# A change to a kernel

A Trainium2 kernel in raw Bass. Each change is traced through the code before it is run; then its result is given, and at the end why.

## The inputs

From the reference program:

~~~python
D_MODEL = 1024
BATCH = 1
SEQ = 256
DEPTH = 2
HEAD_DIM = 64
ATTN_HEADS = 8
ATTN_WIDTH = ATTN_HEADS * HEAD_DIM
GLA_HEADS = 4
GLA_DK = 64
GLA_DV = 128
GLA_K_WIDTH = GLA_HEADS * GLA_DK
GLA_V_WIDTH = GLA_HEADS * GLA_DV
GLA_GATE_RANK = 16
GLA_TAU = 16.0
GLA_CHUNK = 64
MIX_WIDTH = ATTN_WIDTH + GLA_V_WIDTH
IN_WIDTH = 3 * ATTN_WIDTH + 2 * GLA_K_WIDTH + 2 * GLA_V_WIDTH + GLA_GATE_RANK
D_FF = -(-8 * D_MODEL // (3 * 256)) * 256
ROPE_THETA = 500000.0
ROPE_DIM = HEAD_DIM // 4
DILATED_PATTERNS = ((128, 1), (512, 4), (2048, 16))
N_PATTERNS = len(DILATED_PATTERNS)
N_KEYS = DILATED_PATTERNS[0][0] // DILATED_PATTERNS[0][1] + 1
Q_BLOCK = 128
RMS_EPS = 1e-6
F32 = jnp.float32
DEPTH_2 = 1
N_HEADS_FOX = 8
N_HEADS_MOBA = 8
FOX_WIDTH = N_HEADS_FOX * HEAD_DIM
MOBA_WIDTH = N_HEADS_MOBA * HEAD_DIM
MIX_WIDTH_2 = FOX_WIDTH + MOBA_WIDTH
IN_WIDTH_2 = 3 * FOX_WIDTH + 3 * MOBA_WIDTH + N_HEADS_FOX
MOBA_BLOCK = 256
MOBA_TOPK = 3
MOBA_Q_CHUNK = 64
TOP_K = 4
def setup_inputs(seed=0):
    out = dict(first_inputs(seed))
    for name, value in second_inputs(seed + 1).items():
        if name != "x":
            out[name + "_2"] = value
    return out
def setup_inputs(seed=0):
    import zlib
    import numpy as np
    out = dict(_drawn_inputs(seed))
    spreads = {}
    factors = {'b_ada_2': 4.525,
     'g_pre_mix_2': 6.004,
     'g_post_mix_2': 5.861,
     'b_forget_2': 8.0,
     'rel_bias_2': 3.91,
     'g_pre_ffn_2': 2.726,
     'g_post_ffn_2': 8.0,
     'b_router_2': 6.478,
     'b_gate_up_2': 8.0,
     'b_down_2': 52.876}
    for name, (base, spread) in spreads.items():
        noise = np.random.default_rng([zlib.crc32(name.encode()), seed]).standard_normal(out[name].shape)
        drawn = base * np.exp(spread * noise) if base else spread * noise
        out[name] = jnp.asarray(drawn.astype(out[name].dtype))
    for name, factor in factors.items():
        out[name] = (out[name] * factor).astype(out[name].dtype)
    return out
~~~

## The kernel

This version passes the check below. Parts that the changes do not touch are left out, as marked.

~~~python
import math
from contextlib import ExitStack
import concourse.bass as bass
import numpy as np
from concourse import mybir
P = 128
S = 256
T = S // P
D = 1024
KD = D // P
L = 2
HD = 64
AH = 8
# ... lines 14 to 19 left out
FB = F // P
# ... lines 21 to 27 left out
LEADS = 3, LEAD - 1
# ... lines 29 to 36 left out
ROPE = 16
# ... lines 38 to 40 left out
BANK = 512
# ... lines 42 to 46 left out
DN_BLOCKS = 3
# ... lines 48 to 73 left out
def constants():
# ... lines 75 to 77 left out
    half = ROPE // 2
# ... lines 79 to 94 left out
        to = slice(0, P) if t == 0 else slice(P, 3 * P)
# ... lines 96 to 127 left out
PER = dict(
    x_ready=2 * T, sq_post=2 * T, sq_pre=2 * T, rstd_post=2 * T, rstd_pre=2 * T, pre_ready=2 * T,
    sq_attn=1, sq_gla=1, rstd_attn=1, rstd_gla=1, mixed_ready=2, transposed_a=3, transposed_b=3,
    ht_act=6, ht_dve=6, gains_ready=1, post_gains=32, gate_weights=32,
    q_proj=1, q_raw=1, q_rot=1, q_ready=1, k_proj=1, k_raw=1, k_rot=1, k_ready=1,
# ... lines 133 to 142 left out
    dve_step=12, pool_step=2 + 4 * T,
# ... lines 144 to 158 left out
EXPERT_SLOTS = RING + len(SPARE_SLOT)
FIRST_UP, FIRST_DOWN = ((3, 4, 2, 5), (0, 1, 3, 4)), ((SPARE_SLOT[0], 2), (SPARE_SLOT[1], 5))
FIRST_LOADS = [sum(s == n for pair in FIRST_UP + FIRST_DOWN for s in pair) for n in range(EXPERT_SLOTS)]
EXPERT_RING = (0, 1, 3, 4, SPARE_SLOT[0], 2, SPARE_SLOT[1], 5)
def expert_slots():
    at, filled, groups, plan = 0, list(FIRST_LOADS), [[0] * EXPERT_SLOTS for _ in LEADS], {}
# ... lines 165 to 185 left out
GAINS = (("mix_pre_norm", 0, KD), ("attn_out_norm", KD, 4), ("gla_out_norm", KD + 4, 4), ("ffn_pre_norm", 2 * KD, KD))
NGAIN = L * 3 * KD
ROWS_2 = (("b_ada_2", NGAIN, 6 * KD), ("g_pre_mix_2", NGAIN + 6 * KD, KD), ("g_pre_ffn_2", NGAIN + 7 * KD, KD),
          ("c_2", NGAIN + 8 * KD, KD), ("gla_b_gate", NGAIN + 9 * KD, 2 * L))
NROWS = NGAIN + 9 * KD + 2 * L
def times(ap, axis, n):
    return ap.unsqueeze(axis).broadcast_to(tuple(ap.shape[:axis]) + (n,) + tuple(ap.shape[axis:]))
def program(nc, A, const, out):
    ctx = ExitStack()
    with ctx:
# ... lines 196 to 205 left out
        HT = sb("HT", [P, KD, S])
        ring = sb("ring", [P, RING, SLOT])
        K = sb("K", [P, NCONST])
# ... lines 209 to 217 left out
        gain_all = sb("gain_all", [P, NROWS])
        GC = sb("GC", [P, 3 * KD])
        BGATE = sb("BGATE", [P, 2])
# ... lines 221 to 223 left out
        eps, half = sb("eps", [P, 8]), sb("half", [P, 8])
# ... lines 225 to 227 left out
        modc = sb("modc", [P, L, 2 * KD])
        PA, PB, PC, PD = (pb(n) for n in ("PA", "PB", "PC", "PD"))
        def k_(name, rows=P):
# ... lines 231 to 252 left out
        INC_LAYER = [half_rows(ring_r[:, 5, 2 * D:3 * D]), ACTC[:, 4 * D // S:5 * D // S, :]]
        INC_BLOCK = [ACTC[:, 2 * D // S:3 * D // S, :], ACTC[:, 4 * D // S:5 * D // S, :]]
# ... lines 255 to 262 left out
        QF, KF, VF = (ar(0, 1024).rearrange("p (b s) -> p b s", s=S), ar(1024, 1024).rearrange("p (b s) -> p b s", s=S),
# ... lines 264 to 266 left out
        QB, KB, VB = (r5(0, 1024).rearrange("p (b s) -> p b s", s=S), r5(1024, 1024).rearrange("p (b s) -> p b s", s=S),
                      [r5(3072 + AW * t, AW) for t in range(T)])
        BIAS_B = gl(0, AH * 3 * P).rearrange("p (h n) -> p h n", h=AH)
        BIAS_F = gl(AH * 3 * P, AH * 3 * P).rearrange("p (h n) -> p h n", h=AH)
# ... lines 271 to 276 left out
        badac = gain_all[:, NGAIN:NGAIN + 6 * KD]
        gpre = gain_all[:, NGAIN + 6 * KD:NGAIN + 8 * KD].rearrange("p (n c) -> p n c", n=2)
        CROW, BGATE_ALL = gain_all[:, NGAIN + 8 * KD:NGAIN + 9 * KD], NGAIN + 9 * KD
        cols = sb("cols", [P, 4, KD])
# ... lines 281 to 320 left out
        S_ = {}
# ... lines 322 to 340 left out
        ident_loaded, const_loaded, x_loaded, gains_loaded, narrow_loaded = (
            sem(n) for n in ("ident_loaded", "const_loaded", "x_loaded", "gains_loaded", "narrow_loaded"))
        filled = sem("filled")
        gains_t, gains_kept = (sem(n) for n in ("gains_t", "gains_kept"))
        stored = sem("stored")
        def upto(name, l, k):
            return S_[name], l * PER[name] + k
# ... lines 348 to 375 left out
        def attention(h):
            n = h % AH
            q, k, val, bias, pair = (QF, KF, VF, BIAS_F, PC) if h < AH else (QB, KB, VB, BIAS_B, PB)
# ... lines 379 to 384 left out
        def layer_chunk(l, i):
            w = lambda name: A[name][bass.ds(l, 1), :, :].rearrange("l (c p) n -> p (l c) n", p=P)
            if i < IN_CHUNKS + OUT_CHUNKS:
                name, n = ("w_in", IN_ORDER[i]) if i < IN_CHUNKS else ("w_out", i - IN_CHUNKS)
                src, rows, width = w(name)[:, :, n * BANK:(n + 1) * BANK], KD, BANK
# ... lines 390 to 393 left out
            else:
                n = DN_BLOCKS * (i - IN_CHUNKS - OUT_CHUNKS - GU_CHUNKS)
                rows, width = min(DN_BLOCKS, FB - n), D
                src = w("w_down")[:, n:n + rows, :]
# ... lines 398 to 402 left out
        def _(sp):
# ... lines 404 to 419 left out
            for i in range(IN_CHUNKS + OUT_CHUNKS):
# ... lines 421 to 426 left out
                src = A[name][0].rearrange("(c p) n -> p c n", p=P)[:, :, n * BANK:(n + 1) * BANK]
                for h in range(2):
                    rows = slice(h * KD // 2, (h + 1) * KD // 2)
# ... lines 430 to 501 left out
        def _(pool):
            steps = [0]
            def inverse_rms(l, ev, a, b, squares, ready):
                pool.wait_ge(*squares)
                nc.gpsimd.tensor_tensor(st(1, ev, a, b), st(0, ev, a, b), eps[:, a:b], ALU.add) \
                    .then_inc(S_["pool_step"], 1)
# ... lines 508 to 518 stand in the diff
            pool.wait_ge(filled, 1)
# ... lines 520 to 533 stand in the diff
                               .rearrange("l (c p) n -> p (l c) n", p=P)).then_inc(S_["gate_weights"], 16)
                pool.dma_start(WGU[:, :], A["gla_w_gate_up"][bass.ds(l, 1), :, :].rearrange("l r n -> (l r) n")) \
                    .then_inc(S_["gate_weights"], 16)
                for n in range(LEVELS):
# ... lines 538 to 542 left out
                    nc.gpsimd.tensor_tensor(KE[:, n % 2], GKT, EDEC, ALU.mult).then_inc(S_["gla_ke"], 1)
# ... lines 544 to 574 left out
            for part in range(PARTS):
                rows = A["b_gate_up_2"][0].rearrange("e (u h n) -> h e u n", u=2, h=2)[part % 2]
# ... lines 577 to 583 left out
        def _(act):
# ... lines 585 to 587 left out
            for name, at, n in GAINS[:2]:
                act.dma_start(*gain_rows(name, at, n)).then_inc(gains_loaded, 16)
            for name, at, n in ROWS_2:
                act.dma_start(*column_rows(name, at, n)).then_inc(gains_loaded, 16)
            def square(src, t, ev, done):
                A_(JUNK[t], src, ACT.Square, scale=D ** -0.5, accum_out=st(0, ev, t, t + 1)).then_inc(S_[done], 1)
            def norms(l, n, rows_ready, post, pre):
                for t in range(T):
                    act.wait_ge(*rows_ready[t])
# ... lines 597 to 602 stand in the diff
            def fill_rows(l, t):
                act.wait_ge(*upto(("transposed_a", "transposed_b")[t], l, 3))
                for c in range(KD // 2):
                    rows, src = slice(t * P, (t + 1) * P), (PA, PB)[t][:, 0, c * P:(c + 1) * P]
                    if l is not L:
                        last = A_(HTC[:, c, rows], src, ACT.Copy, scale=GC[:, 2 * KD + c:2 * KD + c + 1])
                    else:
                        last = A_(HT[:, c, rows], src, ACT.Identity, scale=cols[:, 2, c:c + 1], bias=cols[:, 3, c:c + 1])
# ... lines 611 to 631 stand in the diff
                act.wait_ge(*chunk_loaded(l, i))
                if l is L:
                    if k >= 2:
                        act.wait_ge(*upto(*USED_2[IN_SPLIT_2[k - 2]]))
                elif k == 2:
                    act.wait_ge(*upto("v_proj", l, 1))
                elif k >= GU + 2:
                    name, count = USED[i - 2]
                    act.wait_ge(*upto(name, l, count))
                A_(to, w, ACT.Copy).then_inc(S_["w_coarse"], 1)
            def rows_coarse(l, n, parts):
                for half, to in enumerate(parts):
                    if half == 0:
                        act.wait_ge(*upto("ht_act", l, 2 * n + 2))
                        act.wait_ge(*upto("ht_dve", l, 2 * n + 2))
                    rows = KD // len(parts)
# ... lines 648 to 659 left out
            def decay(l, n):
# ... lines 661 to 666 left out
                A_(EDEC[:, :, :], DIFF[:, :, :], ACT.Exp, scale=-1.0 / TAU).then_inc(S_["gla_decay"], 1)
            act.wait_ge(x_loaded, 16)
            for t in range(T):
                square(X[:, t, :], t, PRE_MIX, "sq_pre")
# ... lines 671 to 678 stand in the diff
                A_(QRAW.rearrange("p b s -> p (b s)"), banks(PC), ACT.Copy).then_inc(S_["q_raw"], 1)
                coarse(l, 1)
                act.wait_ge(*upto("v_proj", l, 1))
                for t in range(T):
                    last = A_(V[t], PD[:, t, :], ACT.Copy)
# ... lines 684 to 686 left out
                A_(KRAW.rearrange("p b s -> p (b s)"), banks(PA), ACT.Copy).then_inc(S_["k_raw"], 1)
                act.wait_ge(*upto("gv_proj", l, 1))
                A_(GV[:, 0, :], PC[:, 0, :], ACT.Copy).then_inc(S_["gv_ready"], 1)
# ... lines 690 to 695 left out
                A_(DIFF[:, :, :], DIFF[:, :, :], ACT.Exp, scale=-1.0).then_inc(S_["z_step"], 1)
                act.wait_ge(*upto("z_step", l, 2))
                A_(DIFF[:, :, :], DIFF[:, :, :], ACT.Ln, bias=1.0).then_inc(S_["z_step"], 1)
# ... lines 699 to 701 left out
                A_(GKT.rearrange("p a s -> p (a s)"), PB[:, 1, :], ACT.Copy).then_inc(S_["gqk_ready"], 1)
                for h in range(AH):
# ... lines 704 to 710 left out
                    A_(prob[:, 2 + h % 2, :], PA[:, 0, 0:3 * P], ACT.Copy).then_inc(S_["probs_ready"], 1)
                    if h == 0:
                        act.wait_ge(*upto("gv_proj", l, 2))
                        A_(GV[:, 1, :], PA[:, 1, :], ACT.Copy).then_inc(S_["gv_ready"], 1)
                    if h == 3:
                        act.wait_ge(*upto("gr_proj", l, 1))
                        A_(GRS[:, 0, :], PA[:, 1, :], ACT.Copy).then_inc(S_["gr_ready"], 1)
# ... lines 718 to 722 left out
                for t in range(T):
                    last = A_(ar(AW * t, AW), XN[:, t, 0:AW], ACT.Square, scale=AW ** -0.5, accum_out=st(0, ATTN, t, t + 1))
# ... lines 725 to 734 stand in the diff
                fill_rows(l, T - 1)
                act.wait_ge(gains_kept, 1)
# ... lines 737 to 744 left out
                    coarse(l, GU + i + 2)
                hidden_coarse(l, GU_CHUNKS - 1)
# ... lines 747 to 755 stand in the diff
            def take(pair, done, n, q, k, val):
                if q is not None:
                    act.wait_ge(*upto("q_proj", L, n))
                    A_(q.rearrange("p b s -> p (b s)"), banks(pair), ACT.Copy, scale=-SCALE).then_inc(S_["q_ready"], 1)
                elif k is not None:
                    act.wait_ge(*upto("k_proj", L, n))
                    A_(k.rearrange("p b s -> p (b s)"), banks(pair), ACT.Copy).then_inc(S_["k_ready"], 1)
# ... lines 763 to 767 left out
            def take_flipped(n):
                act.wait_ge(flipped_done, n + 1)
                act.wait_ge(gates_biased, 1)
                A_(BIAS_B.rearrange("p h n -> p (h n)")[:, n * D:(n + 1) * D], banks(PD), ACT.Copy).then_inc(bias_b_ready, 1)
# ... lines 772 to 775 left out
            A_(LF[:, 1], LF[:, 1], ACT.Exp, scale=-1.0).then_inc(forget_step, 1)
            act.wait_ge(forget_step, 2)
            A_(LF[:, 1], LF[:, 1], ACT.Ln, bias=1.0).then_inc(forget_step, 1)
            act.wait_ge(dist_done, 1)
            A_(DIST, PD[0:AH, 0, :], ACT.Copy).then_inc(dist_copied, 1)
# ... lines 781 to 791 left out
            def take_half(b):
                act.wait_ge(*upto("k_proj", L, 2 + b))
                A_(KB[:, 2 * b:2 * b + 2, :].rearrange("p b s -> p (b s)"), PA[:, b, :], ACT.Copy).then_inc(S_["k_ready"], 1)
# ... lines 795 to 800 left out
            for h in range(2 * AH):
                if h + 1 < 2 * AH:
                    head_exp(h + 1)
                act.wait_ge(*upto("probs_t", L, h + 1))
# ... lines 805 to 811 stand in the diff
                act.wait_ge(*upto(("transposed_a", "transposed_b")[t], L, 4))
                A_(ROWS[:, t], banks((PC, PD)[t]).rearrange("p (c i r) -> p c r i", i=P, r=UP_ROWS), ACT.Copy)                     .then_inc(S_["ht_act"], 1)
            act.wait_ge(top_ready, 1)
            for t in range(T):
                A_(PROBS(t), TOP(t)[:, 0:TOPK], ACT.Exp, bias=TSUM(t, 0), accum_out=TSUM(t, 1))
            for t in range(T):
                last = A_(WEIGHT(t), LOG(t), ACT.Exp, bias=TSUM(t, 0))
            last.then_inc(top_exp, 1)
            act.wait_ge(*upto("ht_act", L, 4 + 2 * T))
# ... lines 821 to 824 left out
            A_(PARTED.rearrange("p u s -> p (u s)"), PB[:, 1, :], ACT.Copy).then_inc(zeroed_parted, 1)
            def take_rows(G):
                act.wait_ge(*pair_("gathered", G, 1))
                A_(XT[:, 0:KD // 2, :].rearrange("p c n -> p (c n)"), PA[:, 1, :], ACT.Copy).then_inc(S_["xt_act"], 1)
# ... lines 829 to 831 left out
            A_(BIAS[:, BANK:D], BIASES[:, BANK:D], ACT.Identity, bias=1.0).then_inc(bias_coarse, 1)
            mixed, same, late = pair_counts(act)
            with act.Fori(0, mixed + same + late) as G:
                act.wait_ge(*pair_("wt_t", G, 1))
                A_(WT, PB[:, 1, 0:S], ACT.Copy).then_inc(S_["wt_ready"], 1)
                for x in range(2):
# ... lines 838 to 840 left out
                    A_(SIG, (PA, PB)[x][:, 0, :], ACT.Sigmoid, scale=ALPHA).then_inc(S_["sig_ready"], 1)
# ... lines 842 to 847 left out
                A_(YP[:, 0:BANK], PA[:, 0, :], ACT.Copy).then_inc(S_["yp_act"], 1)
            norms(L, 1, [pair_("combined", mixed + same + late, t + 1) for t in range(T)], POST_FFN, None)
        @block.vector
        def _(dve):
            v = nc.vector
            steps = [0]
            def then(l, ins):
                ins.then_inc(S_["dve_step"], 1)
                steps[0] += 1
                dve.wait_ge(*upto("dve_step", l, steps[0]))
            def normed(l, n, ev, t):
                dve.wait_ge(*upto("rstd_pre", l, T * n + t + 1))
                v.tensor_scalar(XN[:, t, :], X[:, t, :], st(2, ev, t, t + 1), None, ALU.mult).then_inc(S_["pre_ready"], 1)
            def fill_rows(l, t):
                dve.wait_ge(*upto(("transposed_a", "transposed_b")[t], l, 3))
                for c in range(KD // 2, KD):
                    rows, src = slice(t * P, (t + 1) * P), (PA, PB)[t][:, 1, (c - KD // 2) * P:(c - KD // 2 + 1) * P]
# ... lines 865 to 870 left out
                last.then_inc(S_["ht_dve"], 1)
            def fill_fine(l, t):
                dve.wait_ge(*upto("ht_dve", l, 4 + t + 1))
                dve.wait_ge(*upto("ht_act", l, 4 + t + 1))
                for c in range(KD):
                    at = slice((c % 4) * P, (c % 4 + 1) * P)
# ... lines 877 to 880 left out
            def residual(l, n, post, pre):
                for t in range(T):
# ... lines 883 to 885 left out
                    then(l, v.tensor_tensor(XN[:, t, :], banks((PC, PD)[t]), POSTG[:, n, :], ALU.mult))
                    behind = t and n == 0
                    if behind and l is not L:
                        fill_rows(l, t - 1)
                    dve.wait_ge(*upto("rstd_post", l, T * n + t + 1))
                    v.scalar_tensor_tensor(X[:, t, :], XN[:, t, :], st(2, post, t, t + 1), X[:, t, :], ALU.mult, ALU.add) \
                        .then_inc(S_["x_ready"], 1)
                    if behind and l is L:
# ... lines 894 to 917 stand in the diff
                    rows = slice(half * KD // len(parts), (half + 1) * KD // len(parts))
                    last = v.tensor_tensor(rest[:, rows, :], HT[:, rows, :], rounding, ALU.subtract)
                last.then_inc(S_["ht_fine"], 1)
            def fine(l, k):
                _, w, rest, rounding = split(l, k)
                dve.wait_ge(*upto("w_coarse", l, k + 1))
                v.tensor_tensor(rest, w, rounding, ALU.subtract).then_inc(S_["w_fine"], 1)
            def modulation(l, some):
                for s in some:
# ... lines 927 to 931 left out
                    else:
                        dve.wait_ge(*upto("ada_used", l, s))
                        ins = v.scalar_tensor_tensor(acc, w, cc[:, kc:kc + 1], acc, ALU.mult, ALU.add)
# ... lines 935 to 940 left out
            def rope(l, raw, rot, cos, sin, tmp, add, ready):
                dve.wait_ge(const_loaded, 16)
                dve.wait_ge(*upto(ready[0] + "_raw", l, 1))
                v.tensor_tensor(tmp, raw, times(k_(cos), 1, 4), ALU.mult).then_inc(S_["dve_step"], 1)
                steps[0] += 1
                dve.wait_ge(*upto(ready[0] + "_rot", l, 1))
                dve.wait_ge(*upto("dve_step", l, steps[0]))
                then(l, v.tensor_tensor(raw, banks(rot).rearrange("p (b s) -> p b s", s=S), times(k_(sin), 1, 4),
                                        ALU.mult))
                add().then_inc(S_[ready], 1)
# ... lines 951 to 982 left out
            def scaled_q(l, n):
# ... lines 984 to 988 left out
                v.tensor_tensor(QE[:, n % 2], GQ, EDEC, ALU.mult).then_inc(S_["gla_qe"], 1)
# ... lines 990 to 1004 left out
            v.tensor_copy(gain_all[:, :], PD[:, 0, 0:NROWS]).then_inc(gains_kept, 1)
            dve.wait_ge(x_loaded, 16)
# ... lines 1007 to 1015 stand in the diff
                rope(l, QRAW, PB, "cos_q", "sin_q", QT, add_q, "q_ready")
                fine(l, 2)
# ... lines 1018 to 1050 left out
                attended(0, PC, 0).then_inc(S_["attn_out"], 1)
                dve.wait_ge(*upto("rstd_attn", l, 1))
                dve.wait_ge(*upto("attn_out", l, 1))
                for t in range(T):
                    last = v.tensor_scalar(XN[:, t, 0:AW], XN[:, t, 0:AW], st(2, ATTN, t, t + 1), None, ALU.mult)
                last.then_inc(S_["mixed_ready"], 1)
                dve.wait_ge(*upto("gla_square", l, 1))
                v.tensor_reduce(st(0, GLA, 0, T * GH), ar(1024, 1024).rearrange("p (g n) -> p g n", n=GDV), X_AXIS,
                                ALU.add).then_inc(S_["sq_gla"], 1)
                dve.wait_ge(*upto("gr_ready", l, 2))
# ... lines 1061 to 1074 stand in the diff
                fill_rows(l, T - 1)
                fill_fine(l, T - 1)
                fine(l, GU + 1)
                dve.wait_ge(*upto("c_silu", l, 1))
                for i in range(GU_CHUNKS):
# ... lines 1080 to 1082 left out
                    v.tensor_tensor(HID[:, i % 2], SG, gate_up_bank(i)[:, :, S:2 * S], ALU.mult).then_inc(S_["act_done"], 1)
# ... lines 1084 to 1089 left out
                    fine(l, GU + i + 2)
                    modulation(l, range(ADA_STEPS)[ADA_BUFFERS * i:ADA_BUFFERS * (i + 1)])
# ... lines 1092 to 1114 stand in the diff
            for n in range(2):
                last = v.tensor_tensor(GATES[n], GATES[n], ADAROWS[:, n * D:(n + 1) * D], ALU.add)
# ... lines 1117 to 1119 left out
            for n in range(2):
                last = v.tensor_tensor(POSTG[:, n, :], POSTG[:, n, :], GATES[n], ALU.mult)
# ... lines 1122 to 1124 left out
            v.tensor_tensor(LF[:, 0], PB[:, 0, 0:T * AH].rearrange("p (t h) -> p t h", t=T),
                            times(brow[:, NE:NE + AH], 1, T), ALU.add).then_inc(forget_in, 1)
# ... lines 1127 to 1146 left out
            for h in range(2 * AH):
# ... lines 1148 to 1151 left out
                elif h in (AH + 5, AH + 7):
                    last = attended(0, PC, 0, ((h - AH - 5) // 2,))
            last.then_inc(S_["mixed_ready"], 1)
# ... lines 1155 to 1161 stand in the diff
                for t in range(T):
                    last = v.tensor_tensor(SELG[:, t], times(k_("iota")[:, 1:1 + SLOTS], 1, 2),
# ... lines 1164 to 1166 left out
                for t in range(T):
                    last = v.tensor_tensor(WG[:, t], SELG[:, t], times(gate_of(t), 2, SLOTS), ALU.mult)
# ... lines 1169 to 1248 left out
            def select_biases(G):
                for x in range(2):
                    v.scalar_tensor_tensor(BIAS_OF[x], k_("expert").broadcast_to((P, P)), EXPERT_OF[:, bass.ds(2 * G + x, 1)], k_("bias_to"),
                                           ALU.is_equal, ALU.mult).then_inc(bias_chosen, 1)
            half = slice(P // 2, P)
# ... lines 1254 to 1258 left out
            def items_pair(G, used):
                for x in range(2):
# ... lines 1261 to 1264 left out
                    v.scalar_tensor_tensor(GATED, (PA, PB)[x][:, 0, :], LIMIT, XL, ALU.min, ALU.mult).then_inc(S_["gated"], 1)
# ... lines 1266 to 1268 left out
                    v.scalar_tensor_tensor(ACTV, SIG, SIG_LIMIT, GATED, ALU.min, ALU.mult).then_inc(S_["actv_ready"], 1)
# ... lines 1270 to 1275 left out
                v.tensor_copy(YP[:, BANK:D], PB[:, 0, :]).then_inc(S_["yp_dve"], 1)
# ... lines 1277 to 1289 left out
        def _(pe):
            mm = nc.tensor.matmul
            def keep_busy(bank, n):
                for _ in range(n):
                    mm(bank[:, 0:S], ident, K[:, 0:S], start=True, stop=True)
# ... lines 1295 to 1308 stand in the diff
                                           XN[:, t, c * P:(c + 1) * P], ident)
            def transpose_mixed(l, half):
                if half == 0 and l is not L:
                    pe.wait_ge(*upto("gr_ready", l, 2))
                pe.wait_ge(*upto("mixed_ready", l, half + 1))
                for t in range(T):
                    for c in range(half * KD // 2, (half + 1) * KD // 2):
                        last = transpose(t, c)
                last.then_inc(S_[("transposed_a", "transposed_b")[half]], 1)
            def transpose_rows(l, t):
                pe.wait_ge(*upto("pre_ready", l, T + t + 1))
# ... lines 1320 to 1323 left out
            def ht_ready(l, n, c):
                if c % 4 == 0:
                    pe.wait_ge(*upto("ht_act", l, 2 * n + c // 4 + 1))
                    pe.wait_ge(*upto("ht_dve", l, 2 * n + c // 4 + 1))
            def project_t(l, i, pair, done, blocks=range(4)):
                w = weights(l, i)
# ... lines 1330 to 1337 stand in the diff
            def project_t_split(l, k, pair, done, blocks=range(4)):
                pe.wait_ge(*upto("w_fine", l, k + 1))
                if k == 0:
                    pe.wait_ge(*upto("ht_fine", l, 1))
                wf, wc = (w.rearrange("p (c n) -> p c n", n=BANK) for w in split(l, k)[2:])
                for b in blocks:
                    acc, dims = pair[:, b // 2, (b % 2) * S:(b % 2 + 1) * S], slice(b * P, (b + 1) * P)
# ... lines 1345 to 1360 left out
            def split_product(l, k, acc, t, c):
                wf, wc = (w.rearrange("p (c n) -> p c n", n=BANK) for w in split(l, k)[2:])
                rows, whole = slice(t * P, (t + 1) * P), (INC_BLOCK if l is L else INC_LAYER)[2 * c // KD]
# ... lines 1364 to 1378 left out
            def project_out(l):
# ... lines 1380 to 1399 left out
                for t in range(T):
                    acc, rows = (PC, PD)[t][:, 1, :], slice(t * P, (t + 1) * P)
# ... lines 1402 to 1448 left out
            def level(l, n):
# ... lines 1450 to 1454 left out
                for a in range(GH // 2):
                    for t in range(T):
                        for r in range(2):
                            dims, cols, to = slice(r * HD, (r + 1) * HD), slice(t * P, (t + 1) * P), (2 * t + a) * P
                            if n < LEVELS - 1:
                                last = mm(PB[:, r, to:to + P], k[dims, a, cols], q[dims, a, cols], start=True, stop=True)
                            elif t == 0:
                                last = mm(PB[:, r, to:to + P], k[dims, a, 0:P], q[dims, a, P:S], start=True, stop=True)
                last.then_inc(S_["gla_scores"], 1)
            pe.sem_inc(S_["dn_done"], PER["dn_done"])
            pe.sem_inc(S_["combined"], T)
            pe.sem_inc(S_["ada_cols"], 1)
            pe.wait_ge(ident_loaded, 16)
# ... lines 1468 to 1477 stand in the diff
                rotate(l, QRAW, PB, "q_rot")
                project_t_split(l, 1, PA, "k_proj")
                project_split(l, 2, PC, "gv_proj", range(1))
                pe.wait_ge(*upto("gate_weights", l, 32))
                pe.wait_ge(*upto("k_raw", l, 1))
                for c in range(KD):
                    last = mm(PA[0:GR, 0, 0:S], WLOW[:, c, :], HT[:, c, :], start=c == 0, stop=c == KD - 1)
# ... lines 1485 to 1514 left out
                for h in range(GH):
                    cols = slice(h * P, (h + 1) * P)
# ... lines 1517 to 1525 left out
                for i in range(GU_CHUNKS):
# ... lines 1527 to 1530 left out
                    for t in range(T):
                        acc = gate_up_bank(i)[:, t, :].rearrange("p (u n) -> p u n", u=2)
                        rows = slice(t * P, (t + 1) * P)
                        if i == 0:
                            pe.wait_ge(*upto("ht_act", l, 4 + t + 1))
                            pe.wait_ge(*upto("ht_dve", l, 4 + t + 1))
# ... lines 1537 to 1549 left out
                for tiles, blocks in (*((t, range(DN_BLOCKS)) for t in one), (both, range(DN_BLOCKS, tail)),
# ... lines 1551 to 1553 left out
                    for f in blocks:
                        if f % 2 == 0 and tiles != (1,):
                            pe.wait_ge(*upto("hidden_fine", l, f // 2 + 1))
                        if f == FB - 2 and tiles == (0,):
# ... lines 1558 to 1561 left out
                            last.then_inc(S_["ada_mod"], 1)
# ... lines 1563 to 1566 left out
                        for t in tiles:
                            rows = slice(t * P, (t + 1) * P)
                            for n in range(2):
                                acc, at = (PC, PD)[t][:, n, :], slice(n * BANK, (n + 1) * BANK)
                                mm(acc, ACTC[:, f, rows], wc[:, at], start=f == 0, stop=False)
                                mm(acc, ACTC[:, f, rows], wf[:, at], start=False, stop=False)
                                last = mm(acc, ACTF[:, f, rows], wc[:, at], start=False, stop=f == FB - 1)
                        if f == FB - 1 or f % DN_BLOCKS == DN_BLOCKS - 1 and tiles != (0,):
                            last.then_inc(S_["dn_done"], 1)
                pe.wait_ge(*upto("x_ready", l, T + 1))
# ... lines 1577 to 1586 stand in the diff
                    pe.wait_ge(flipped_loaded, 32)
                else:
                    pe.wait_ge(bias_b_ready, n)
                for b in range(2):
                    at = (2 * n + b) * BANK
# ... lines 1592 to 1598 stand in the diff
                    last = mm(PB[:, 0, t * AH:(t + 1) * AH], HT[:, c, t * P:(t + 1) * P], WF[:, c, :], start=c == 0,
                              stop=c == KD - 1)
# ... lines 1601 to 1701 left out
            def gate_up_chunk(x, k, slot, loaded):
                pe.wait_ge(efull[slot], loaded)
                for c in (2 * k, 2 * k + 1):
                    for u in range(2):
                        for h in range(2):
                            at = (c % 2) * 2 * D + (2 * u + h) * BANK
# ... lines 1708 to 1845 left out
def kernel(**inputs):
# ... lines 1847 to 1850 left out
    for name in _INS:
        a = np.ascontiguousarray(inputs[name])
        arrays[name] = a
        A[name] = nc.dram_tensor(name, a.shape, mybir.dt.from_np(a.dtype), kind="ExternalInput").ap()
# ... lines 1855 to 1859 left out
~~~

## The check

Each version is built for the chip and then run in the instruction-level simulator with its race detector on. The run must end, and the outputs must be finite and agree with the reference within bounds. A version can fail by a data race, a semaphore race, a deadlock, NaN or inf, wrong values, a read of memory that it has not written, or a refusal by the build. The simulator fills memory that was never written with NaN and refuses most reads of bytes that still belong to an earlier tile.

## Change 1, to the kernel above

~~~diff
--- before.py
+++ after.py
@@ -508,11 +508,18 @@
                 steps[0] += 1
                 pool.wait_ge(*upto("pool_step", l, steps[0]))
                 nc.gpsimd.tensor_tensor(st(2, ev, a, b), st(1, ev, a, b), half[:, a:b], ALU.pow).then_inc(ready, 1)
+            def layer_gains(l):
+                for _, at, n in GAINS:
+                    nc.gpsimd.tensor_copy(GC[:, at:at + n], gain_all[:, bass.ds(l * n + L * at, n)])
+                last = nc.gpsimd.tensor_copy(BGATE[:, :], gain_all[:, bass.ds(l * 2 + BGATE_ALL, 2)])
+                last.then_inc(S_["gains_ready"], 1)
             def norms(l, n, post, pre):
                 for t in range(T):
                     inverse_rms(l, post, t, t + 1, upto("sq_post", l, T * n + t + 1), S_["rstd_post"])
                     if pre is not None:
                         inverse_rms(l, pre, t, t + 1, upto("sq_pre", l, T + T * n + t + 1), S_["rstd_pre"])
+                    if t == 0 and n == 1 and l + 1 < L:
+                        layer_gains(l + 1)
             nc.gpsimd.memset(eps[:, :], EPS)
             nc.gpsimd.memset(half[:, :], -0.5).then_inc(filled, 1)
             nc.gpsimd.memset(ones[:, :], 1.0).then_inc(filled, 1)
@@ -520,14 +527,10 @@
             for t in range(T):
                 inverse_rms(0, PRE_MIX, t, t + 1, upto("sq_pre", 0, t + 1), S_["rstd_pre"])
             pool.wait_ge(gains_kept, 1)
-            with pool.Fori(0, L) as l:
+            layer_gains(0)
+            for l in range(L):
                 steps[0] = T
                 pool.wait_ge(*upto("ada_cols", l, 1))
-                pool.wait_ge(*upto("pre_ready", l, T))
-                for _, at, n in GAINS:
-                    nc.gpsimd.tensor_copy(GC[:, at:at + n], gain_all[:, bass.ds(l * n + L * at, n)])
-                last = nc.gpsimd.tensor_copy(BGATE[:, :], gain_all[:, bass.ds(l * 2 + BGATE_ALL, 2)])
-                last.then_inc(S_["gains_ready"], 1)
                 nc.gpsimd.memset(ring[:, 5, 0:1024], 0.0).then_inc(S_["zeros_set"], 1)
                 row = lambda name: A[name][bass.ds(l, 1), :]
                 pool.dma_start(WLOW[:, :, :], A["w_in"][bass.ds(l, 1), :, IN_CHUNKS * BANK:]
@@ -597,6 +600,10 @@
                     square(banks((PC, PD)[t]), t, post, "sq_post")
                     if t and n == 0:
                         fill_rows(l, t - 1)
+                    if t and n == 1 and l is not L:
+                        act.wait_ge(*upto("ada_mod", l, 2))
+                        A_(modc[:, l:l + 1, :], PC[:, 0:1, 0:2 * KD], ACT.Copy).then_inc(S_["ada_cols"], 1)
+                        fill_first(l + 1, 0)
                     if pre is not None:
                         act.wait_ge(*upto("x_ready", l, T * n + t + 1))
                         square(X[:, t, :], t, pre, "sq_pre")
@@ -611,21 +618,28 @@
                         if c < KD // 2 - 1:
                             last.then_inc(row_act, 1)
                 last.then_inc(S_["ht_act"], 1)
-            def fill_ht(l, n, halves=range(2)):
+            def fill_first(l, t):
+                act.wait_ge(*upto(("transposed_a", "transposed_b")[t], l, 1))
+                if t == 0 and l is not L:
+                    act.wait_ge(*upto("gains_ready", l, 1))
+                elif t == 0:
+                    act.wait_ge(cols_ready, 1)
+                for c in (0, 1, 4, 5):
+                    rows, src = slice(t * P, (t + 1) * P), (PA, PB)[c // 4][:, 0, c % 2 * S + t * P:c % 2 * S + (t + 1) * P]
+                    if l is not L:
+                        last = A_(HT[:, c, rows], src, ACT.Copy, scale=GC[:, c:c + 1])
+                    else:
+                        last = A_(HT[:, c, rows], src, ACT.Identity, scale=cols[:, 0, c:c + 1], bias=cols[:, 1, c:c + 1])
+                last.then_inc(S_["ht_act"], 1)
+            def fill_mixed(l, halves=range(2)):
                 for half in halves:
-                    act.wait_ge(*upto(("transposed_a", "transposed_b")[half], l, n + 1))
-                    if half == 0 and l is not L:
-                        act.wait_ge(*upto("gains_ready", l, 1))
-                    elif half == 0:
-                        act.wait_ge(cols_ready, 1)
+                    act.wait_ge(*upto(("transposed_a", "transposed_b")[half], l, 2))
                     for b in range(2):
                         c, src = 4 * half + b, (PA, PB)[half][:, 0, b * S:(b + 1) * S]
                         if l is not L:
-                            last = A_(HT[:, c, :], src, ACT.Copy, scale=GC[:, n * KD + c:n * KD + c + 1])
-                        elif n == 1:
+                            last = A_(HT[:, c, :], src, ACT.Copy, scale=GC[:, KD + c:KD + c + 1])
+                        else:
                             last = A_(HT[:, c, :], src, ACT.Copy)
-                        else:
-                            last = A_(HT[:, c, :], src, ACT.Identity, scale=cols[:, n, c:c + 1], bias=cols[:, n + 1, c:c + 1])
                     last.then_inc(S_["ht_act"], 1)
             def coarse(l, k):
                 i, w, _, to = split(l, k)
@@ -671,8 +685,9 @@
             act.dma_start(REL[0:BUCKETS, :], A["rel_bias_2"]).then_inc(rel_ready, 16)
             act.dma_start(brow[:, 0:NE], A["b_router_2"].broadcast_to((P, NE))).then_inc(small_loaded, 16)
             act.dma_start(brow[:, NE:NE + AH], A["b_forget_2"].broadcast_to((P, AH))).then_inc(small_loaded, 16)
-            with act.Fori(0, L) as l:
-                fill_ht(l, 0)
+            for l in range(L):
+                for t in range(1 if l else 0, T):
+                    fill_first(l, t)
                 rows_coarse(l, 0, INC_LAYER)
                 coarse(l, 0)
                 act.wait_ge(*upto("q_proj", l, 1))
@@ -725,10 +740,10 @@
                 last.then_inc(S_["sq_attn"], 1)
                 act.wait_ge(*upto("gla_done", l, 1))
                 A_(ar(1024, 1024), banks(PD), ACT.Square, scale=GDV ** -0.5).then_inc(S_["gla_square"], 1)
-                fill_ht(l, 1, (0,))
+                fill_mixed(l, (0,))
                 coarse(l, OUT)
                 coarse(l, GU)
-                fill_ht(l, 1, (1,))
+                fill_mixed(l, (1,))
                 rows_coarse(l, 1, [OUTC])
                 norms(l, 0, [upto("mix_done", l, n) for n in MIX_TILE], POST_MIX, PRE_FFN)
                 coarse(l, GU + 1)
@@ -747,9 +762,7 @@
                 for k in range(DN + 2, DN + DN_CHUNKS):
                     coarse(l, k)
                 norms(l, 1, [upto("dn_done", l, PER["dn_done"] + n) for n in DN_TILE], POST_FFN, PRE_MIX)
-                act.wait_ge(*upto("ada_mod", l, 2))
-                A_(modc[:, bass.ds(l, 1), :], PC[:, 0:1, 0:2 * KD], ACT.Copy).then_inc(S_["ada_cols"], 1)
-            fill_ht(L, 0)
+            fill_first(L, 1)
             rows_coarse(L, 0, INC_BLOCK)
             coarse(L, 0)
             coarse(L, 1)
@@ -805,7 +818,7 @@
                 if h >= 2:
                     act.wait_ge(*upto("attended", L, h - 1))
                 A_(prob[:, 2 + h % 2, :], PA[:, h % 2, 0:3 * P], ACT.Copy).then_inc(S_["probs_ready"], 1)
-            fill_ht(L, 1)
+            fill_mixed(L)
             norms(L, 0, [upto("mix_done", L, n) for n in MIX_TILE], POST_MIX, PRE_FFN)
             fill_rows(L, T - 1)
             for t in range(T):
@@ -894,24 +907,50 @@
                         fill_rows(l, t - 1)
                     elif behind:
                         fill_fine(l, t - 1)
+                    if t and n == 1 and l is not L:
+                        assert steps[0] == PER["dve_step"], steps
+                        if l + 1 == L:
+                            steps[0] = 0
+                            block_columns()
+                        fill_first(l + 1, 0)
                     if pre is not None:
                         normed(l, n + 1, pre, t)
-            def fill_ht(l, n, halves=range(2)):
+            def fill_first(l, t):
+                dve.wait_ge(*upto(("transposed_a", "transposed_b")[t], l, 1))
+                if t == 0 and l is not L:
+                    dve.wait_ge(*upto("gains_ready", l, 1))
+                for c in (2, 3, 6, 7):
+                    rows, src = slice(t * P, (t + 1) * P), (PA, PB)[c // 4][:, 1, c % 2 * S + t * P:c % 2 * S + (t + 1) * P]
+                    if l is not L:
+                        last = v.tensor_scalar(HT[:, c, rows], src, GC[:, c:c + 1], None, ALU.mult)
+                    else:
+                        last = v.tensor_scalar(HT[:, c, rows], src, cols[:, 0, c:c + 1], cols[:, 1, c:c + 1], ALU.mult, ALU.add)
+                last.then_inc(S_["ht_dve"], 1)
+            def fill_mixed(l, halves=range(2)):
                 for half in halves:
-                    dve.wait_ge(*upto(("transposed_a", "transposed_b")[half], l, n + 1))
-                    if half == 0 and l is not L:
-                        dve.wait_ge(*upto("gains_ready", l, 1))
+                    dve.wait_ge(*upto(("transposed_a", "transposed_b")[half], l, 2))
                     for b in range(2):
                         c, src = 4 * half + 2 + b, (PA, PB)[half][:, 1, b * S:(b + 1) * S]
                         if l is not L:
-                            last = v.tensor_scalar(HT[:, c, :], src, GC[:, n * KD + c:n * KD + c + 1],
-                                                   None, ALU.mult)
-                        elif n == 1:
+                            last = v.tensor_scalar(HT[:, c, :], src, GC[:, KD + c:KD + c + 1], None, ALU.mult)
+                        else:
                             last = v.tensor_copy(HT[:, c, :], src)
-                        else:
-                            last = v.tensor_scalar(HT[:, c, :], src, cols[:, n, c:c + 1], cols[:, n + 1, c:c + 1],
-                                                   ALU.mult, ALU.add)
                     last.then_inc(S_["ht_dve"], 1)
+            def block_columns():
+                dve.wait_ge(small_loaded, 16 * 2)
+                dve.wait_ge(gains_kept, 1)
+                dve.wait_ge(*upto("ada_cols", L, 1))
+                dve.wait_ge(*upto("ada_rows", L, 0))
+                for n in range(2):
+                    for m in range(2):
+                        last = v.tensor_tensor(modc[:, n, m * KD:(m + 1) * KD], modc[:, n, m * KD:(m + 1) * KD],
+                                               badac[:, (3 * n + m) * KD:(3 * n + m + 1) * KD], ALU.add)
+                then(L, last)
+                for n in range(2):
+                    v.scalar_tensor_tensor(cols[:, 2 * n, :], modc[:, n, KD:2 * KD], 1.0, gpre[:, n, :], ALU.add, ALU.mult)
+                    last = v.tensor_copy(cols[:, 2 * n + 1, :], modc[:, n, 0:KD])
+                last.then_inc(cols_ready, 1)
+                dve.wait_ge(cols_ready, 1)
             def rows_fine(l, n, rest, parts):
                 dve.wait_ge(*upto("ht_coarse", l, n + 1))
                 for half, rounding in enumerate(parts):
@@ -1007,9 +1046,10 @@
             for t in range(T):
                 normed(0, 0, PRE_MIX, t)
             dve.wait_ge(filled, 2)
-            with dve.Fori(0, L) as l:
+            for l in range(L):
                 steps[0] = 0
-                fill_ht(l, 0)
+                for t in range(1 if l else 0, T):
+                    fill_first(l, t)
                 rows_fine(l, 0, INF, INC_LAYER)
                 fine(l, 0)
                 fine(l, 1)
@@ -1061,14 +1101,14 @@
                 for t in range(T):
                     last = v.tensor_tensor(XN[:, t, AW:D], PD[:, t, :], GRS[:, t, :], ALU.mult)
                 then(l, last)
-                fill_ht(l, 1, (0,))
+                fill_mixed(l, (0,))
                 dve.wait_ge(*upto("rstd_gla", l, 1))
                 for t in range(T):
                     w = XN[:, t, AW:D].rearrange("p (h n) -> p h n", n=GDV)
                     last = v.tensor_tensor(w, w, times(st(2, GLA, t * GH, (t + 1) * GH), 2, GDV), ALU.mult)
                 last.then_inc(S_["mixed_ready"], 1)
                 fine(l, OUT)
-                fill_ht(l, 1, (1,))
+                fill_mixed(l, (1,))
                 rows_fine(l, 1, OUTF, [OUTC])
                 fine(l, GU)
                 residual(l, 0, POST_MIX, PRE_FFN)
@@ -1092,23 +1132,7 @@
                 dve.wait_ge(*upto("ada_mod", l, 1))
                 v.tensor_copy(ring[:, 5, bass.ds(3 * D - l * D, D)], banks(PA)).then_inc(S_["ada_rows"], 1)
                 residual(l, 1, POST_FFN, PRE_MIX)
-                assert steps[0] == PER["dve_step"], steps
-            steps[0] = 0
-            dve.wait_ge(small_loaded, 16 * 2)
-            dve.wait_ge(gains_kept, 1)
-            dve.wait_ge(*upto("ada_cols", L, 1))
-            dve.wait_ge(*upto("ada_rows", L, 0))
-            for n in range(2):
-                for m in range(2):
-                    last = v.tensor_tensor(modc[:, n, m * KD:(m + 1) * KD], modc[:, n, m * KD:(m + 1) * KD],
-                                           badac[:, (3 * n + m) * KD:(3 * n + m + 1) * KD], ALU.add)
-            then(L, last)
-            for n in range(2):
-                v.scalar_tensor_tensor(cols[:, 2 * n, :], modc[:, n, KD:2 * KD], 1.0, gpre[:, n, :], ALU.add, ALU.mult)
-                last = v.tensor_copy(cols[:, 2 * n + 1, :], modc[:, n, 0:KD])
-            last.then_inc(cols_ready, 1)
-            dve.wait_ge(cols_ready, 1)
-            fill_ht(L, 0)
+            fill_first(L, 1)
             rows_fine(L, 0, INF, INC_BLOCK)
             fine(L, 0)
             dve.wait_ge(ada_rows_loaded, 32)
@@ -1155,7 +1179,7 @@
             dve.wait_ge(*upto("attended", L, 2 * AH))
             reciprocals(L, T * AH)
             attended(T * AH, PB, AW).then_inc(S_["mixed_ready"], 1)
-            fill_ht(L, 1)
+            fill_mixed(L)
             residual(L, 0, POST_MIX, PRE_FFN)
             fill_rows(L, T - 1)
             def select(G, slot_of, gate_of):
@@ -1295,14 +1319,27 @@
             def weights(l, i):
                 pe.wait_ge(*chunk_loaded(l, i))
                 return ring[:, i % DENSE_SLOTS, :]
-            def transposes(l, n):
-                for t in range(T):
-                    pe.wait_ge(*upto("pre_ready", l, T * (n // 2) + t + 1))
-                    for c in range(KD):
-                        last = transpose(t, c)
-                        if t == T - 1 and c == KD // 2 - 1:
-                            last.then_inc(S_["transposed_a"], 1)
-                last.then_inc(S_["transposed_b"], 1)
+            def transpose_first(l, t):
+                pe.wait_ge(*upto("pre_ready", l, t + 1))
+                for c in range(KD):
+                    last = transpose(t, c)
+                last.then_inc(S_[("transposed_a", "transposed_b")[t]], 1)
+            def project_first(l):
+                transpose_first(l, 0)
+                pe.wait_ge(*upto("ada_cols", l, 1))
+                keep_busy(PC[:, 1, :], 3)
+                w = weights(l, 0).rearrange("p (c n) -> p c n", n=BANK)
+                for t in range(T):
+                    pe.wait_ge(*upto("ht_act", l, t + 1))
+                    pe.wait_ge(*upto("ht_dve", l, t + 1))
+                    rows = slice(t * P, (t + 1) * P)
+                    for b in range(4):
+                        if t == 0 and b == 3:
+                            transpose_first(l, 1)
+                        for c in range(KD):
+                            last = mm(PC[:, b // 2, b % 2 * S + t * P:b % 2 * S + (t + 1) * P], w[:, c, b * P:(b + 1) * P],
+                                      HT[:, c, rows], start=c == 0, stop=c == KD - 1)
+                last.then_inc(S_["q_proj"], 1)
             def transpose(t, c):
                 pair, b = (PA, c) if c < KD // 2 else (PB, c - KD // 2)
                 return nc.tensor.transpose(pair[:, b // 2, (b % 2) * S + t * P:(b % 2) * S + (t + 1) * P],
@@ -1330,8 +1367,6 @@
                 w = w.rearrange("p (c n) -> p c n", n=BANK)
                 for b in blocks:
                     for c in range(KD):
-                        if i == 0 and b == 0:
-                            ht_ready(l, 0, c)
                         last = mm(pair[:, b // 2, (b % 2) * S:(b % 2 + 1) * S], w[:, c, b * P:(b + 1) * P],
                                   HT[:, c, :], start=c == 0, stop=c == KD - 1)
                 last.then_inc(S_[done], 1)
@@ -1468,10 +1503,8 @@
             pe.wait_ge(gains_loaded, 16 * (len(GAINS) + len(ROWS_2)))
             nc.tensor.transpose(PD[:, 0, 0:NROWS], GROWS, ident[0:NROWS, 0:NROWS]).then_inc(gains_t, 1)
             pe.wait_ge(filled, 2)
-            with pe.Fori(0, L) as l:
-                transposes(l, 0)
-                pe.wait_ge(*upto("ada_cols", l, 1))
-                project_t(l, 0, PC, "q_proj")
+            for l in range(L):
+                project_first(l)
                 project_split(l, 0, PD, "v_proj")
                 pe.wait_ge(const_loaded, 16)
                 pe.wait_ge(*upto("q_raw", l, 1))
@@ -1577,10 +1610,7 @@
                 for n in range(2 * KD):
                     last = mm(PC[:, 0, n:n + 1], ASUM[:, n * P:(n + 1) * P], ones[:, 0:1], start=True, stop=True)
                 last.then_inc(S_["ada_mod"], 1)
-                keep_busy(PB[:, 1, :], 7)
                 pe.wait_ge(*upto("ada_rows", l, 1))
-            transposes(L, 0)
-            pe.wait_ge(*upto("ada_cols", L, 1))
             def flip(n):
                 if n == 0:
                     pe.wait_ge(dist_copied, 1)
@@ -1592,7 +1622,7 @@
                     last = mm(PD[:, b, :], k_("flip"), FLIPPED.rearrange("p h n -> p (h n)")[:, at:at + BANK], start=True,
                               stop=True)
                 last.then_inc(flipped_done, 1)
-            project_t(L, 0, PC, "q_proj")
+            project_first(L)
             pe.wait_ge(narrow_loaded, 32)
             for t in range(T):
                 for c in range(KD):
~~~

### Trace

**Step 1. The hunks.**
- Pool: `layer_gains` copies `gain_all` into `GC` and `BGATE`. It is called for 0 before the loop and for `l + 1` in `norms` at t=0, n=1. `Fori` becomes `range`, and the `pre_ready` wait goes.
- ACT `norms`: the `modc` copy from PC bank 0 and `fill_first(l + 1, 0)` move inside, at t=1, n=1.
- ACT and DVE: `fill_ht` splits into `fill_first` (a row tile of HT) and `fill_mixed`. The loops are unrolled.
- DVE `residual`: the assert, `block_columns` (`modc`, `cols`) and `fill_first(l + 1, 0)` move inside.
- PE: `transposes` becomes `transpose_first`. `project_first` uses PA, PB and PC, with `keep_busy(PC[:, 1, :], 3)`. The old `keep_busy(PB[:, 1, :], 7)` and the `ht_ready` calls for the first projection go.

**Step 2. Indices of the first fill.** Transpose c writes pair c//4, bank b//2, offset `(b % 2) * S + t * P`. ACT takes c=0,1,4,5: b is 0,1, bank 0, offset `c % 2 * S + t * P`. DVE takes c=2,3,6,7: b is 2,3, bank 1, same offset. All eight blocks match, and the two readers hold different banks.

**Step 3. Counts.** `ht_act` has PER 6: two first fills, two mixed, two rows. For l=1, t=0 the wait is 7; layer 0 gives 6 and `fill_first(1, 0)` the seventh. `transposed_a` and `transposed_b` each still get one increment per first phase, now meaning tile 0 and tile 1. `rows_coarse` waits for 2 on both fills, so both tiles are in. `pre_ready` at l=1, t=0 is 5: two initial, two from n=0, one from n=1, t=0. The numbers agree.

**Step 4. Can the ring of waits at a layer end close on itself?** For l=0, DVE copies PA (`ada_rows`), then runs residual t=0 and `normed`, giving `pre_ready` 5. PE passes `x_ready` T+1, forms the columns in PC bank 0 (`ada_mod` 2), passes `ada_rows`, and transposes tile 0. ACT squares PD, waits `ada_mod` 2, copies PC and gives `ada_cols` 2. Pool's `layer_gains(1)` follows its t=0 statistics, whose inputs do not need the new fill. DVE t=1 needs `rstd_post` from ACT's PD square, which ACT issues before `fill_first`. DVE then fills tile 0 and norms tile 1. PE needs both tile-0 fills before `transpose_first(l, 1)`, and that needs `pre_ready` 6, which comes after DVE's fill. No cycle appears.

**Step 5. PSUM sharing.** PE transposes tile 1 into the same four banks only after `ht_act` and `ht_dve` reach t=0's count, so neither reader is still there. While ACT and DVE read tile 1, PE works in PC. In PC, b=0..2 write the first halves of their regions, the transposes intervene, then b=3, then t=1. Each accumulation group closes before the next `start=True` in its bank. That start clears bits rather than data, as the Trainium skill's PSUM page states. ACT's `modc` copy of PC is covered by PE's `ada_cols` wait. PC bank 1 was released by `x_ready` T+1, and PD by the `pre_ready` that follows residual t=1.

**Step 6. GC and the removed Pool wait.** `layer_gains(1)` overwrites GC after Pool has waited `sq_pre` for n=1, t=0. ACT raised that after its layer-0 row fills and after `x_ready`, which DVE raised after its own fills. The ring slot 5 memset follows Pool's t=1 `sq_pre` wait, beyond DVE's modulation and `ada_rows`. In layer 0, `layer_gains(0)` stands behind `gains_kept`. The lines defining aliases such as `JUNK` are left out; `norms(L, 0)` already writes JUNK after `fill_rows` has filled HT, so an overlap with HT is unlikely.

**Step 7. The tail into L.** For l=1, `steps[0]` is 12 at the assert, because `normed` counts no step. It is then zeroed, and `then(L, last)` makes it 1 as before. `block_columns` waits `ada_cols` 3, which ACT gives without needing `cols_ready`. ACT's `fill_first(L, 0)` waits `cols_ready`. `l + 1` gives the small integer 2, so `l is L` holds under CPython. Final-stage calls with l = L skip the new branches.

**Step 8. The added `keep_busy`: who wrote its operands?** Its line is `mm(bank[:, 0:S], ident, K[:, 0:S], start=True, stop=True)`. It reads 256 columns of K. Before it, for l=0, PE waits on `ident_loaded` 16, `gains_loaded`, `filled` 2, `pre_ready` 1 and `ada_cols` 1. The last is PE's own `sem_inc`. K's semaphore is waited on PE by `pe.wait_ge(const_loaded, 16)`, which stands after `project_first(l)` and `project_split(l, 0, PD, "v_proj")`.

Could another wait carry that order? `pre_ready` 1 comes from DVE's `normed`, behind `x_loaded`, ACT's squares and Pool's statistics. The printed DVE wait on `const_loaded` is inside `rope`, much later. `ones` and `half` come from `filled`. None of the printed links involves the constant load. Queue order alone is not enough either: the Trainium skill's page on DMA bandwidth and descriptors says completion is not FIFO per issuing engine.

The removed `keep_busy(PB[:, 1, :], 7)` stood at the end of a layer, after PE's const wait, so it was covered. The new place in layer 0 is not.

**Step 9. How much hangs on an unseen line?** The DMAs that fill `ident` and K are left out. If the `ident_loaded` transfer carried all of `K[:, 0:256]`, the access would be ordered. The identity is only `P` = 128 columns wide, and its semaphore is separate from `const_loaded`, so at least columns 128 to 255 probably belong to the other transfer. The result in PC bank 1 is overwritten by b=2 and b=3 with `start=True`, so values would not suffer. The symptom is an unordered DMA write against a PE read. If the constants had not landed, it would be a read of unwritten bytes.

**Step 10. Forecast.** Waits, indices and banks of the reordered fills hold. The exposed place is the first layer's `keep_busy` reading `K[:, 0:S]` ahead of `const_loaded`. A data race between the constant load and that matmul is the likeliest outcome. The remaining doubt is the unseen split of the constant DMA.

Verdict before the run: it fails with a data race (chance of passing: 38 in 100).

### Result

The version failed with a data race.

~~~text
RaceCondition: Single-core race (core 0)
READ(K) without proper synchronization with prior op WRITE(K) that updates const_loaded to 16, but this READ only waited on const_loaded >= 0. The prior op is SDMA packets on HWDGE queue of SP (qSPDynamicHW) engines 0,1,2,3,4,5,6,7,8,9,10,11,12,13,14,15 (#7 on engine 0).
Prior Instruction I-67 :  SP DMACopy out=[dt.float32@K_set+128:[[4320, 128], [1, 4192]]] in=[dt.float32@constants_set+128:[[4320, 128], [1, 4192]]] queue=qSPDynamicHW mode=Copy oob_is_err=True cce_op=AluOpType.bypass single_packet=False ant_dge_precooked=True  update:S[const_loaded]+=16
Current Instruction I-4532 :  PE Matmult wait:S[ada_cols]>=1 out=[dt.float32@PC_set+512:[[1024, 128], [1, 256]]] in=[dt.float32@K_set:[[4320, 128], [1, 256]], dt.float32@K_set:[[4320, 128], [1, 128]]] start_tensor_calc=True stop_tensor_calc=True tile_size=(128, 128) tile_position=(0, 0) 
~~~

## Trying a fix

Step 8 found this. Matmult I-4532 reads `[1, 256]` of K; I-67 writes from column 128 and raises `const_loaded`, on which this read waited for 0. The stationary 128 columns lie outside I-67's write. A repair must keep the early `keep_busy` inside them, which needs no new wait on PE.

~~~diff
--- before.py
+++ after.py
@@ -1314,7 +1314,7 @@
         def _(pe):
             mm = nc.tensor.matmul
-            def keep_busy(bank, n):
+            def keep_busy(bank, n, width=S):
                 for _ in range(n):
-                    mm(bank[:, 0:S], ident, K[:, 0:S], start=True, stop=True)
+                    mm(bank[:, 0:width], ident, K[:, 0:width], start=True, stop=True)
             def weights(l, i):
                 pe.wait_ge(*chunk_loaded(l, i))
@@ -1328,5 +1328,5 @@
                 transpose_first(l, 0)
                 pe.wait_ge(*upto("ada_cols", l, 1))
-                keep_busy(PC[:, 1, :], 3)
+                keep_busy(PC[:, 1, :], 6, P)
                 w = weights(l, 0).rearrange("p (c n) -> p c n", n=BANK)
                 for t in range(T):
~~~

Six products of `P` columns stream as many columns as three of `S`, and both operands are now the columns that PE already reads as `ident` in its transposes, after `ident_loaded`. Other callers keep width `S`. No semaphore count changes, and PC bank 1 is still overwritten by b=2 and b=3. The remaining risk is a second fault hidden behind this early one, in the layer-end fills or in aliases on left-out lines. Chance of passing: 77 in 100.

The patched version passed the check.

The pass confirms that the first `keep_busy` no longer reads K columns of the constant load. The simulator alone ran it, not a chip. The patch cures the fault without a new wait and keeps the early filler, in six narrower products. A wait on `const_loaded` before the call would be another repair, with added order, so "A repair must keep the early `keep_busy` inside them" is too strong. "overwritten by b=2 and b=3" is false: the filler lies in columns 0 to 127 of PC bank 1, and b=3 writes 256 to 511.

## Why change 1 failed

The rule, from the message and the page of the Trainium skill on DMA: data is known to have landed only at the full semaphore count, and a DMA queued earlier need not finish first. Before the change the layer-end filler was protected because it stood behind PE's own wait for the constants in the same layer.

On a chip the order is equally absent, but the product is dead. It fills columns 0 to 255 of PC bank 1, which b=2 overwrites for t=0 and t=1 with `start=c == 0`, and the PSUM page says such a matmul overwrites. Outputs should be unharmed (not run on a chip).

The trace in hindsight. The trace's forecast was right, and step 8 decided it by listing PE's waits before the first `keep_busy` and finding `const_loaded` only later.

One sentence of step 9 is false. It says that b=2 and b=3 overwrite the `keep_busy` result, but in the failing version that result lies in columns 0 to 255 of PC bank 1, which only b=2 writes; b=3 writes columns 256 to 511. Its conclusion, that values would not suffer, stands. Recounted and right: `ht_act` 7 and `pre_ready` 5 at l=1, and `ada_cols` 1 from PE's own `sem_inc`.

Step 9 guessed at left-out DMA lines, "at least columns 128 to 255 probably belong to the other transfer". The message settles this. Step 6 rested on a guess about the unseen JUNK alias, and step 7's `ada_cols` 3 on an unprinted PER entry. The patched version's pass gives no sign of a fault in either under the simulator. The trace named no second fault.

To carry over. When a filler or warm-up matmul is moved earlier in a kernel, list every byte of its operands and check, for the first loop trip, that the full count of each part's load has been waited for before the read, either on its own engine or on another engine whose later signal it waits for. A discarded result does not exempt the read from the race detector.
